# Extra indirect scatters of the staged window tiles into fifteen DRAM scratch tiles with varied row layouts, added after the real stores

A Trainium2 kernel in Tile, reviewed for correctness before it was run.

## The reference

~~~python
import numpy as np
def setup_inputs():
    batch, c, h, w = (16, 64, 64, 64)
    window_size = 8
    stride = 4
    return {'x': np.random.randn(batch, c, h, w).astype(np.float32), 'window_size': window_size, 'stride': stride}
def reference(x: np.ndarray, window_size: int, stride: int) -> np.ndarray:
    batch, c, h, w = x.shape
    n_h = (h - window_size) // stride + 1
    n_w = (w - window_size) // stride + 1
    result = np.zeros((batch, n_h, n_w, c, window_size, window_size), dtype=np.float32)
    for i in range(n_h):
        for j in range(n_w):
            h_start = i * stride
            w_start = j * stride
            result[:, i, j] = x[:, :, h_start:h_start + window_size, w_start:w_start + window_size].copy()
    return result
import numpy as _np_drawn
_drawn = setup_inputs
def setup_inputs():
    _np_drawn.random.seed(192896458)
    return _drawn()
~~~

## The kernel before

This version passed the check below.

~~~python
from contextlib import ExitStack
import concourse.bass as bass
import concourse.tile as tile
from concourse import bass_utils, mybir
from concourse._compat import with_exitstack
@with_exitstack
def kernel_body(
    ctx: ExitStack,
    tc: tile.TileContext,
    x: bass.AP,
    window_size: int,
    stride: int,
    out: bass.AP,
):
    nc = tc.nc
    P = nc.NUM_PARTITIONS
    B, C, H, W = x.shape
    Bo, NH, NW, Co, WSo, WSo2 = out.shape
    WS = int(window_size)
    ST = int(stride)
    assert Bo == B and Co == C and WSo == WS and WSo2 == WS
    f32 = mybir.dt.float32
    i32 = mybir.dt.int32
    ALU = mybir.AluOpType
    HQ = 4
    CH = P // (B * HQ)
    CL = C // CH
    RB = H // HQ
    NSLOT = RB // ST
    NWIN = NH * NW
    CFREE = CL * WS * WS
    assert HQ == 4 and CH == 2 and WS == 2 * ST
    lpool = ctx.enter_context(tc.tile_pool(name="lpool", bufs=1))
    ipool = ctx.enter_context(tc.tile_pool(name="ipool", bufs=1))
    gpool = ctx.enter_context(tc.tile_pool(name="gpool", bufs=1))
    L = lpool.tile([P, CL, RB, W], f32)
    x_v = x.rearrange("b (ch cl) (hq r) w -> hq (b ch) cl (r w)", ch=CH, hq=HQ)
    NCH = 4
    cw = CL // NCH
    for k in range(NCH):
        for q in range(HQ):
            (nc.sync, nc.scalar)[q % 2].dma_start(
                out=L[q::HQ, k * cw : (k + 1) * cw, :, :],
                in_=x_v[q, :, k * cw : (k + 1) * cw, :],
            )
    def itile(name):
        return ipool.tile([P, 1], i32, name=name)
    pi, tb, tq, tc_, idx, idx_last = (itile(n) for n in ("pi", "tb", "tq", "tc", "idx", "idx_last"))
    nc.gpsimd.iota(pi[:, :], pattern=[[0, 1]], base=0, channel_multiplier=1)
    nc.vector.tensor_scalar(out=tb[:, :], in0=pi[:, :], scalar1=3, scalar2=None, op0=ALU.logical_shift_right)
    nc.vector.tensor_scalar(out=tc_[:, :], in0=pi[:, :], scalar1=2, scalar2=1, op0=ALU.logical_shift_right, op1=ALU.bitwise_and)
    nc.vector.tensor_scalar(out=tq[:, :], in0=pi[:, :], scalar1=HQ - 1, scalar2=None, op0=ALU.bitwise_and)
    nc.vector.tensor_scalar(out=tb[:, :], in0=tb[:, :], scalar1=float(NWIN * CH), scalar2=None, op0=ALU.mult)
    nc.vector.tensor_tensor(out=tb[:, :], in0=tb[:, :], in1=tc_[:, :], op=ALU.add)
    nc.vector.tensor_scalar(out=tc_[:, :], in0=tq[:, :], scalar1=float(NSLOT * NW * CH), scalar2=None, op0=ALU.mult)
    nc.vector.tensor_tensor(out=idx[:, :], in0=tb[:, :], in1=tc_[:, :], op=ALU.add)
    nc.vector.tensor_scalar(out=tq[:, :], in0=tq[:, :], scalar1=float(HQ - 1), scalar2=float(2 * B * NWIN * CH), op0=ALU.is_equal, op1=ALU.mult)
    nc.vector.tensor_tensor(out=idx_last[:, :], in0=idx[:, :], in1=tq[:, :], op=ALU.add)
    HCL = CL // 2
    idx_h, idx_hlast = itile("idx_h"), itile("idx_hlast")
    for d, e in ((idx_h, idx), (idx_hlast, idx_last)):
        nc.vector.tensor_scalar(out=d[:, :], in0=e[:, :], scalar1=2.0, scalar2=None, op0=ALU.mult)
    o_v = out.rearrange("b i j (ch cl) r w -> (b i j ch) (cl r w)", ch=CH)
    o_h = out.rearrange("b i j (ch cl) r w -> (b i j ch) (cl r w)", ch=2 * CH)
    nxt = [min(p + 1, 31) for p in range(32)]
    order = [(j, s) for j in range(NW) for s in range(NSLOT)]
    TAIL, BACK = 2, 3
    o_q = out.rearrange("b i j (ch cl) r w -> i j b ch (cl r w)", ch=CH)
    def free(st):
        tc.declare_no_dep(st.ins, group="stores", reason="each store writes rows of its own")
        tc.add_to_no_dep_group("stores", st.ins)
    UNITS = 18
    G = [gpool.tile([P, 2 * HCL, WS, WS], f32, name=f"G{n}") for n in range(UNITS // 2)]
    at = 0
    def window(j, s, half):
        nonlocal at
        cols = slice(j * ST, j * ST + WS)
        last = s == NSLOT - 1
        if half is None:
            n, c0 = 2, 0
            at += at % 2
        else:
            n, c0 = 1, half * HCL
        u = at % UNITS
        at += n
        cs = slice(c0, c0 + n * HCL)
        g = G[u // 2][:, u % 2 * HCL : (u % 2 + n) * HCL, :, :]
        if not last:
            nc.scalar.copy(out=g, in_=L[:, cs, s * ST : s * ST + WS, cols])
        else:
            nc.vector.tensor_copy(out=g[:, :, 0:ST, :], in_=L[:, cs, s * ST : RB, cols])
            nc.vector.stream_shuffle(out=g[:, :, ST:WS, :], in_=L[:, cs, 0:ST, cols], mask=nxt)
        if (j, s) in order[-TAIL:]:
            g_q = g.rearrange("(m q) c r w -> q m (c r w)", q=HQ)
            for q in range(HQ - 1 if last else HQ):
                free(nc.sync.dma_start(out=o_q[q * NSLOT + s, j], in_=g_q[q]))
            return
        if half is None:
            o, ix = o_v, (idx_last if last else idx)
        else:
            o, ix = o_h, (idx_hlast if last else idx_h)
        st = nc.gpsimd.indirect_dma_start(
            out=o,
            out_offset=bass.IndirectOffsetOnAxis(ap=ix[:, 0:1], axis=0),
            in_=g.rearrange("p c r w -> p (c r w)"),
            in_offset=None,
            element_offset=(s * NW + j) * CH * CFREE + (half or 0) * HCL * WS * WS,
            bounds_check=B * NWIN * CH * (1 if half is None else 2) - 1,
            oob_is_err=False,
        )
        free(st)
    EARLY = 12
    for j, s in order[:EARLY]:
        window(j, s, 0)
    late = list(order[:EARLY])
    rest = list(order[EARLY:])
    while late:
        for w in late[:2]:
            window(*w, 1)
        for w in rest[:2]:
            window(*w, None)
        late, rest = late[2:], rest[2:]
    for w in rest[:-TAIL]:
        window(*w, None)
    at -= 2 * BACK
    for w in rest[-TAIL:]:
        window(*w, None)
_INS = ['x', 'window_size', 'stride']
_OUTS = [((16, 15, 15, 64, 8, 8), 'float32')]
_NUMBERS = {'window_size': 8, 'stride': 4}
def kernel(**inputs):
    import numpy as _np
    import concourse.bacc as _bacc
    import concourse.tile as _tile
    from concourse import mybir as _mybir
    from concourse.bass_utils import run_bass_kernel_spmd as _run
    nc = _bacc.Bacc("TRN2", target_bir_lowering=False, num_devices=1)
    arrays, args = {}, []
    for name in _INS:
        if name in _NUMBERS:
            args.append(_NUMBERS[name])
            continue
        a = _np.ascontiguousarray(inputs[name])
        if a.dtype.kind in "iu":
            a = a.astype(_np.int64)
        arrays[f"in_{name}_dram"] = a
        args.append(nc.dram_tensor(f"in_{name}_dram", a.shape, _mybir.dt.from_np(a.dtype), kind="ExternalInput").ap())
    for i, (shape, dtype) in enumerate(_OUTS):
        dt = _mybir.dt.from_np(_np.dtype(dtype))
        args.append(nc.dram_tensor(f"out_{i}_dram", shape, dt, kind="ExternalOutput").ap())
    with _tile.TileContext(nc) as tc:
        kernel_body(tc, *args)
    r = _run(nc, [arrays], core_ids=[0])
    got = tuple(r.results[0][f"out_{i}_dram"] for i in range(len(_OUTS)))
    return got[0]
~~~

## The change

The kernel still gathers every 8x8 window into staging tiles and scatters them to the output as before. After that work it scatters some of the same staging tiles into DRAM scratch tiles of 8192 rows by 2048 floats. Each scratch tile gets its own mapping from partition to destination row: the real layout, rotated and permuted forms of it, and power-of-two pitches. This lets the cost of the scatter be compared across address patterns while the real output stays intact.

~~~diff
--- before.py
+++ after.py
@@ -124,8 +124,55 @@
         window(*w, None)
     at -= 2 * BACK
     for w in rest[-TAIL:]:
         window(*w, None)
+    dpool = ctx.enter_context(tc.tile_pool(name="dpool", bufs=1, space=bass.MemoryType.DRAM))
+    NR = 8192
+    pe, pk, pm, phq, pch, phq2, pch2, pb2, pn = (itile(n) for n in ("pe", "pk", "pm", "phq", "pch", "phq2", "pch2", "pb2", "pn"))
+    def split(d, shift, mask):
+        nc.vector.tensor_scalar(out=d[:, :], in0=pi[:, :], scalar1=shift, scalar2=mask, op0=ALU.logical_shift_right, op1=ALU.bitwise_and)
+    split(pe, 3, 15)
+    split(pk, 0, 7)
+    split(pm, 0, 15)
+    split(pn, 4, 7)
+    split(phq, 0, 3)
+    split(pch, 2, 1)
+    split(phq2, 1, 3)
+    split(pch2, 0, 1)
+    nc.vector.tensor_scalar(out=pb2[:, :], in0=phq[:, :], scalar1=4.0, scalar2=None, op0=ALU.mult)
+    nc.vector.tensor_tensor(out=pb2[:, :], in0=pb2[:, :], in1=pe[:, :], op=ALU.add)
+    nc.vector.tensor_scalar(out=pb2[:, :], in0=pb2[:, :], scalar1=15, scalar2=None, op0=ALU.bitwise_and)
+    count = 0
+    def rows(terms, steps):
+        nonlocal count
+        ix, tmp = itile(f"ix{count}"), itile(f"tmp{count}")
+        scratch = dpool.tile([NR, 2048], f32, name=f"scratch{count}")
+        count += 1
+        for n, (v, m) in enumerate(terms):
+            d = tmp if n else ix
+            nc.vector.tensor_scalar(out=d[:, :], in0=v[:, :], scalar1=float(m), scalar2=None, op0=ALU.mult)
+            if n:
+                nc.vector.tensor_tensor(out=ix[:, :], in0=ix[:, :], in1=tmp[:, :], op=ALU.add)
+        for n, r in enumerate(steps):
+            free(nc.gpsimd.indirect_dma_start(
+                out=scratch[:, :],
+                out_offset=bass.IndirectOffsetOnAxis(ap=ix[:, 0:1], axis=0),
+                in_=G[n].rearrange("p c r w -> p (c r w)"),
+                in_offset=None,
+                element_offset=r * 2048,
+                bounds_check=NR - 1,
+                oob_is_err=False,
+            ))
+    real = [2 * n for n in range(5)]
+    rows([(pe, 450), (pch, 1), (phq, 120)], real)
+    rows([(pb2, 450), (pch, 1), (phq, 120)], real)
+    rows([(pe, 450), (pch2, 1), (phq2, 120)], real)
+    for m in range(5):
+        rows([(pe, 1 << m), (pk, 16 << m)], [(128 << m) * n for n in range(4)])
+    for m in range(5, 10):
+        rows([(pe, 1 << m), (pk, 1)], [8 * n for n in range(4)])
+    rows([(pm, 4), (pn, 64)], [512 * n for n in range(4)])
+    rows([(pm, 512), (pn, 1)], [8 * n for n in range(4)])
 _INS = ['x', 'window_size', 'stride']
 _OUTS = [((16, 15, 15, 64, 8, 8), 'float32')]
 _NUMBERS = {'window_size': 8, 'stride': 4}
 def kernel(**inputs):
~~~

## The check

The check is the build for the chip, then a run in the instruction-level simulator with its race detector on. The run must end, and the outputs must be finite and agree with the reference within bounds. The ways it can end:

A. it passes
B. a data race: two accesses to the same memory (SBUF, PSUM or DRAM) that nothing orders, a PSUM bank conflict among them
C. a semaphore race: a wait that different increments can meet, or an increment or clear that is not ordered with a wait and can change what the wait sees
D. deadlock or hang: instructions wait on each other for ever, whether the build finds the cycle, the simulator stops, or the run times out
E. NaN or inf turns up in an output or on the way
F. wrong values: finite, but they differ from the reference by more than the check allows
G. a read of memory that was never written or still holds another tile's data, or an access out of bounds
H. the build refuses the kernel: no space, an operand or instruction that the hardware rules do not allow, or a check of the builder such as low-precision accumulation
I. the chip stops the program with an error

## The review, before the run

**Output path.** No added instruction names `out`, `L` or the old index tiles as a destination. `pi` is only read again. The real stores keep their operands and their dependencies on the copies.

**Rows within one scratch tile.** This matters most, because `free(...)` drops the ordering between scatters, so rows must be disjoint within and across steps.
- First `rows` call: row = 450·(p>>3) + 120·(p&3) + ((p>>2)&1) + r, with r in {0,2,4,6,8}. The term ch+r covers 0..9 once each, and 360+9 < 450. All rows are distinct, with maximum 6750+360+1+8 = 7119.
- Second call: `pb2` = (4·hq + e) & 15 rotates e for each hq, so (pb2, hq, ch) is still a bijection of p.
- Third call: `pch2`, `phq2` and `pe` take bit 0, bits 1–2 and bits 3–6, again a bijection.
- m = 0..4: row = (e + 16k + 128n) << m, unique. The maximum at m=4 is 2032 + 6144 = 8176 < 8192.
- m = 5..9: row = e·2^m + k + 8n. k+8n covers 0..31, and the pitch is at least 32. The maximum is 7680+31 = 7711.
- Last two calls: 4·(pm + 16·pn + 128n), at most 2044, and 512·pm + pn + 8n, at most 7711. Both are unique.

No write passes row 8191, even with `element_offset=r * 2048`. `bounds_check=NR - 1` never drops a row.

**Reads of G.** Each scatter reads a full `G[n]`, 32·8·8 = 2048 floats per partition, matching the scratch row. Counting `at`: 12 early halves, six rounds of 6 bring it to 48, then 34 full windows bring it to 116, and `at -= 2 * BACK` gives 110. The tail writes G[1] and G[2]. The other last writers are window 25 of that run for G[4], window 30 for G[0] and window 33 for G[3]. All are fully written, since `stream_shuffle` fills the lower half on every partition. The copies are not in the "stores" group, so the read-after-write edges remain. Nothing writes G afterwards.

**Index tiles.** Each call makes its own `ix{count}` and `tmp{count}`, written only by VectorE; `ix{count}` is read by Pool DMAs through a tracked operand. Products stay far below 2^24, so the fp32 arithmetic on int32 is exact. The shift-and-mask form is the one already used for `tc_`; a shift of 0 is harmless.

**Space.** L takes 128 KiB and nine G tiles take 72 KiB per partition. The 47 one-column tiles add about 1.5 KiB at 32 B each. That is about 201.5 KiB, against the roughly 208 KiB usable per partition given by the Trainium skill's "SBUF — State Buffer". The scratch is 15 × 64 MiB = 960 MiB of DRAM, small beside a 24 GiB stack. Distinct names give distinct tags, as the existing `G{n}` list relies on.

**Semaphores and queues.** There are 15+20+20+8 = 63 more Pool DMAs. No compute waits on them; the final drain does. Semaphores are generated as for the existing roughly 70 scatters. Any schedule that respects the remaining edges is acyclic, and no slot is reused.

**Least trusted place.** `free` on the writes of a pool tile is new; earlier it covered only writes to `out`. G[4] is ready before G[0], so step 4 of a five-step call may be scheduled before step 0, the first write in code order. If slot allocation were tied to the first traced write, the build could object. If the first scheduled write takes the slot, nothing goes wrong: every scratch tile has its own slot and waits for no release. Lesser doubts are `G[n].rearrange` on a whole tile without a slice, and the size of the scratch for the build or the simulator's bookkeeping.

**Numerics.** Scratch bytes left unwritten stay NaN but are never read. The output is a pure copy.

Chances: A 80%, B 4%, C 1%, D 3%, E 1%, F 1%, G 2%, H 7%, I 1%.
Forecast: A

## The result

The version passed the check. It also gave the right result on a Trainium2 chip.

## An earlier try

An earlier version of this change failed with a data race:

~~~text
RaceCondition: Single-core race (core 0)
WRITE(scratch_419) without proper synchronization with prior op WRITE(scratch_419) that updates DMASW6_49 to 144, but this WRITE only waited on DMASW6_49 >= 128. Both are SDMA packets (numbered per (queue, engine) ring, over the whole run, in the order their producers registered them): prior is packet #70 on SWDGE queue 0 (qPoolDynamic) engine 0; current is packet #75 on SWDGE queue 0 (qPoolDynamic) engine 0: same ring (engine 0), but no packet from #70 up to (not including) #75 carries DMB or WB, and a bit on the later packet itself orders nothing before it. Remedy: DMB or WB on the earlier p [cut]
Prior Instruction I-449 :  PL DMACopy wait:S[DMASW6_49]>=128 out=[dt.float32@scratch_419_set:[[2048, 12288], [1, 2048]]] in=[dt.float32@G0_101_set:[[2048, 128], [1, 2048]], dt.int32@ix0_440_set:[[1, 128], [1, 1]], R[Pool_val_12287_447]] queue=qPoolDynamic mode=Copy oob_is_err=False cce_op=AluOpType.bypass single_packet=False ant_dge_precooked=False  update:S[DMASW6_49]+=16
[cut]
~~~

From that version to this one:

~~~diff
--- before.py
+++ after.py
@@ -126,8 +126,7 @@
     for w in rest[-TAIL:]:
         window(*w, None)
     dpool = ctx.enter_context(tc.tile_pool(name="dpool", bufs=1, space=bass.MemoryType.DRAM))
-    NR = 12288
-    scratch = dpool.tile([NR, 2048], f32, name="scratch")
+    NR = 8192
     pe, pk, pm, phq, pch, phq2, pch2, pb2, pn = (itile(n) for n in ("pe", "pk", "pm", "phq", "pch", "phq2", "pch2", "pb2", "pn"))
     def split(d, shift, mask):
         nc.vector.tensor_scalar(out=d[:, :], in0=pi[:, :], scalar1=shift, scalar2=mask, op0=ALU.logical_shift_right, op1=ALU.bitwise_and)
@@ -146,6 +145,7 @@
     def rows(terms, steps):
         nonlocal count
         ix, tmp = itile(f"ix{count}"), itile(f"tmp{count}")
+        scratch = dpool.tile([NR, 2048], f32, name=f"scratch{count}")
         count += 1
         for n, (v, m) in enumerate(terms):
             d = tmp if n else ix
~~~

## Why

The riskiest place is the set of unordered scatters into scratch. Each one goes through `free(...)`, which calls `tc.declare_no_dep` and adds the instruction to the "stores" group, so Tile adds no wait between two scatters on account of the bytes they write. Two scatters that no other wait orders are then safe only if they never write the same bytes.

The earlier try decides how much hangs on this. It had one `scratch` tile, created before `rows`, for all fifteen calls. The race detector stopped on two writes to `scratch_419`. The prior write, reading `G0_101` through `ix0_440`, raises `DMASW6_49` to 144, and the later write had waited only for 128. Both packets were on one ring, yet the report finds nothing between #70 and #75 that orders their completion.

The row numbers show why such a pair collides. In the first call the rows are 450·`pe` + 120·`phq` + `pch` + r. The second call replaces `pe` by `pb2`, which is `pe` rotated by 4·`phq` modulo 16, and the third keeps `pe` and takes the other two fields, `pch2` and `phq2`, from other bits of the partition number. Each is a permutation of the same 16 × 4 × 2 combinations. All three calls therefore write the same 128 rows for each r, with different mappings from partition to row. The power-of-two calls reuse low rows again. The later instruction is cut from the report. A distance of five packets fits the first step of the second call, since `real` has five steps, but the text does not prove it.

The new version moves the tile into the function: `scratch = dpool.tile([NR, 2048], f32, name=f"scratch{count}")`. Equal row numbers in two calls are now different DRAM. `NR` also fell to 8192, but that cannot have cured the race: the row formulas did not change, and their largest row is 8176.

Within one call the scatters still share a tile without ordering, so the rows must differ. For `range(5)` the row is (e + 16k + 128n) << m, with e below 16 and k below 8, so no two agree. For `range(5, 10)` it is e·2^m + k + 8n. Here k + 8n fills 0..31 and the smallest pitch is 32. Starting that second form at m = 4 would break it: e = 0, k = 0, n = 2 and e = 1, k = 0, n = 0 both give row 16, and unordered writes would meet (not run).

The reads of `G` keep their ordering. Only the DMAs are in the group; the copies and shuffles that fill `G` are not. The `at` counter puts the tail windows in `G[1]` and `G[2]`, and every tile from `G[0]` to `G[4]` is fully written before a scatter reads it. No code writes `G` after `rows` starts.

Space also holds: 128 KiB for `L`, 72 KiB for the nine `G` tiles and about 1.5 KiB for 47 index tiles.

The comparison of values covers `out` only. Scratch is never read back, so nothing shown confirms that its rows hold the intended data. Nor is it shown how Tile would treat equal tile names in `dpool`.

## On a chip

The run on a Trainium2 chip gave the right output, so the window copy itself is not left open. The scratch contents are: no code reads them, and the Trainium skill's "DMA: Bandwidth & Descriptors" says that DMAs are ordered only by waiting on a completion semaphore, so they rest on the separate tile of each call and on the row arithmetic inside it.

## The review in hindsight

The forecast of A was right. The deciding step was to see that "`free(...)` drops the ordering between scatters, so rows must be disjoint within and across steps", and then to work out every formula, including "the pitch is at least 32". The count that puts the tail in `G[1]` and `G[2]` was right too.

There is one real gap. The review checked rows only inside each scratch tile and never said that different calls produce the same rows. Its own finding that the second and third calls are bijections of p implies it: the same 128 rows come up for each r. So the tile created inside `rows` is what prevents the race, and the review touches on it under space, with distinct names giving distinct tags, and in "every scratch tile has its own slot", without tying it to the race. The earlier try failed on the shared tile.

The doubt about which step writes a scratch tile first did no harm in the build.

## What to carry to other kernels

Where DMAs are declared independent, list the byte ranges of every pair in the group, across calls of a helper as well as inside one. A permuted index that covers the same set of rows still collides with the original. Sharing a queue or ring does not order two DMAs' writes to the same bytes: here the race report names two packets on the same ring. Giving each call a destination of its own removes the cross-call overlap, and the rows inside a call must then be shown distinct by arithmetic.
